# A change to a kernel

A Trainium2 kernel in raw Bass. Each change is traced through the code before it is run; then its result is given, and at the end why.

## The inputs

From the reference program:

~~~python
D_MODEL = 1024
BATCH = 1
SEQ = 512
DEPTH = 1
N_MIXERS = 2
N_META = 16
FOX_HEADS = 16
FOX_HEAD_DIM = D_MODEL // FOX_HEADS
FOX_Q_BLOCK = 128
HGRN_EXPAND = 128
HGRN_HEADS = D_MODEL // HGRN_EXPAND
HGRN_DK = HGRN_EXPAND
HGRN_DV = D_MODEL // HGRN_HEADS
HGRN_CHUNK = 64
FFN_HIDDEN = -(-8 * D_MODEL // (3 * 256)) * 256
N_FOX = (DEPTH + N_MIXERS - 1) // N_MIXERS
N_HGRN = DEPTH // N_MIXERS
EPS = 1e-6
GLA_HEADS = 4
GLA_DK = D_MODEL // 2 // GLA_HEADS
GLA_DV = D_MODEL // GLA_HEADS
GLA_GATE_RANK = 16
GLA_GATE_TAU = 16.0
GLA_CHUNK = 64
GLA_IN = 2 * GLA_HEADS * GLA_DK + GLA_HEADS * GLA_DV + GLA_GATE_RANK + GLA_HEADS * GLA_DV
MLA_HEADS = 8
MLA_NOPE = 128
MLA_ROPE = 64
MLA_V = D_MODEL // MLA_HEADS
MLA_Q_LORA = D_MODEL // 4
MLA_KV_LORA = D_MODEL // 8
MLA_IN = MLA_Q_LORA + MLA_KV_LORA + MLA_ROPE
MLA_SCALE = (MLA_NOPE + MLA_ROPE) ** -0.5
ROPE_THETA = 10000.0
Q_BLOCK = 128
MOE_GROUPS = 8
MOE_PER_GROUP = 8
MOE_EXPERTS = MOE_GROUPS * MOE_PER_GROUP
def setup_inputs(seed=0):
    out = dict(first_inputs(seed))
    for name, value in second_inputs(seed + 1).items():
        if name != "x":
            out[name + "_2"] = value
    return out
def setup_inputs(seed=0):
    import zlib
    import numpy as np
    out = dict(_drawn_inputs(seed))
    spreads = {}
    factors = {'attn_norm': 3.454, 'fox_q_norm': 5.936, 'fox_k_norm': 4.235, 'ffn_norm': 4.125}
    for name, (base, spread) in spreads.items():
        noise = np.random.default_rng([zlib.crc32(name.encode()), seed]).standard_normal(out[name].shape)
        drawn = base * np.exp(spread * noise) if base else spread * noise
        out[name] = __import__('jax').numpy.asarray(drawn.astype(out[name].dtype))
    for name, factor in factors.items():
        out[name] = (out[name] * factor).astype(out[name].dtype)
    return out
~~~

## The kernel

This version passes the check below. Parts that the changes do not touch are left out, as marked.

~~~python
from contextlib import ExitStack
import concourse.bass as bass
from concourse import mybir
F32 = mybir.dt.float32
F32R = mybir.dt.float32r
I32 = mybir.dt.int32
U32 = mybir.dt.uint32
ALU = mybir.AluOpType
ACT = mybir.ActivationFunctionType
AX = mybir.AxisListType.X
P = 128
EPS = 1e-6
NEG = -1e30
W_SLOTS = 2
CK_SLOTS = 4
# ... lines 16 to 18 left out
class Count:
    def __init__(self, eng, sem):
        self.eng, self.sem, self.n = eng, sem, 0
# ... lines 22 to 24 left out
    def wait(self):
        self.eng.wait_ge(self.sem, self.n)
    def link(self, ins):
        self.inc(ins)
        self.wait()
def wait(eng, sem, value):
    if not isinstance(value, int) or value > 0:
        eng.wait_ge(sem, value)
def program(nc, x, meta_tokens, attn_norm, ffn_norm, final_norm, fox_w_in, fox_b_f, fox_q_norm, fox_k_norm,
            fox_w_out, ffn_w_in, ffn_w_out, attn_norm_2, ffn_norm_2, final_norm_2, gla_w_in, gla_w_gate,
            gla_b_gate, gla_out_norm, gla_w_o, moe_w_group, moe_w_expert, moe_w1, moe_w3, moe_w2, out):
    _, SEQ, D = x.shape
    META = meta_tokens.shape[0]
    T = SEQ // P
    KD = D // P
    HEADS = fox_b_f.shape[1]
    HD = D // HEADS
# ... lines 42 to 49 left out
    CH = 64
# ... lines 51 to 65 left out
    with ExitStack() as ctx:
# ... lines 67 to 71 left out
        def bank(b, n=1):
            return ps[:, b * 512:(b + n) * 512]
# ... lines 74 to 78 left out
        xres_t = sb("xres", T * D)
        hT_t, hTr = with_halves("hT", KD * SEQ, 0, KD * SEQ)
        xn_t = sb("xn", T * D)
# ... lines 82 to 86 left out
        qgain = sb("qgain", 1)
        kgain = sb("kgain", 1)
        bf = sb("bf", HEADS)
# ... lines 90 to 92 left out
        tri = sb("tri", P)
        strict = sb("strict", P)
        ones = sb("ones", P)
        amask = sb("amask", P)
        gmask = sb("gmask", P)
        ss = sb("ss", 8)
        rstd = sb("rstd", 8)
        ssq = sb("ssq", 9 * HEADS)
        rsq = sb("rsq", 9 * HEADS)
        zf = sb("zf", 5 * HEADS)
        zt = sb("zt", 5 * HEADS)
        cc = sb("cc", 5 * HEADS)
        ncc = sb("ncc", 5 * HEADS)
# ... lines 106 to 113 left out
        xres = xres_t[:, :].rearrange("p (t d) -> p t d", t=T)
        hT = wring[:, W_SLOTS * 4096:].rearrange("p (k s) -> p k s", k=KD)
        hTh = [hTr[:, k * SEQ:(k + 1) * SEQ] for k in range(KD)]
        xn = xn_t[:, :].rearrange("p (t d) -> p t d", t=T)
# ... lines 118 to 133 left out
        scr = [arena[:, 4096:5120], arena[:, 5120:6144]]
# ... lines 135 to 139 left out
        hTl_first = [bigr[:, (k // 2) * 4 * D + 3 * D + (k % 2) * SEQ:(k // 2) * 4 * D + 3 * D + (k % 2 + 1) * SEQ] for k in range(KD)]
# ... lines 141 to 167 left out
        s_ms = sem("mean_square_ready")
        s_pw = sem("root_taken")
        s_dve = sem("dve_self")
        s_act = sem("act_self")
        s_ss = sem("squares_summed")
        s_xn = sem("normed")
# ... lines 174 to 176 left out
        s_mB = sem("proj_done")
        s_eA = sem("proj_out_act")
        s_eD = sem("proj_out_dve")
# ... lines 180 to 183 left out
        s_sqh = sem("head_squares")
        s_rs = sem("head_rstd")
        s_lf = sem("forget_log")
        s_cps = sem("decay_sums")
        s_c = sem("decay_ready")
# ... lines 189 to 199 left out
        s_res = sem("residual_added")
# ... lines 201 to 203 left out
        s_x2 = sem("x2_ready")
# ... lines 205 to 261 left out
        def add_tile(name, cols, parts, release=None, ends=None):
            w = len(tiles)
            slot = w % W_SLOTS
            k = max(a + n for a, n, _, _ in parts)
            view = wring[:, slot * 4096:slot * 4096 + k * cols].rearrange("p (k n) -> p k n", k=k)
            slot_count[slot] += 16 * len(parts)
            if release is None:
                chunk_at[name] = len(chunks)
                for c in range(k if cols == 512 else 1):
                    chunks.append((name, c) if cols == 512 else (name, None))
                    if ends is None or c < k - 1 and cols == 512:
                        n_ck[0] += 1
                        released.append((s_ck, n_ck[0]))
                    else:
                        released.append(ends)
                release = (s_lo, len(chunks))
            tiles.append((slot, [(view[:, a:a + n, c:c + s.shape[2]], s) for a, n, c, s in parts], release))
            tile_at[name], tile_ready[name] = view, (s_w[slot], slot_count[slot])
        unitsB = []
        for name, c0, n in (("k", D, 2), ("q", 0, 2), ("f", 4 * D, 1), ("v", 2 * D, 2), ("g", 3 * D, 2)):
# ... lines 282 to 288 stand in the diff
                cols = HEADS if name == "f" else 512
                parts = [(0, KD, 0, W0[:, :, c0 + j * 512:c0 + j * 512 + cols])]
                if name == "g":
                    add_tile(f"{name}{j}", cols, parts, release=(s_mg, T * (j + 1)))
                else:
                    add_tile(f"{name}{j}", cols, parts, ends=(s_mB, len(unitsB)))
        attn_end = len(chunks)
# ... lines 296 to 298 left out
        n_ck[0] -= CK_SLOTS - 1
# ... lines 300 to 315 left out
        n_ck[0] -= CK_SLOTS - 1
        unitsG = []
        for name, c0, n in (("a", 2 * QK + D, 1), ("q", 0, 1), ("k", QK, 1), ("v", 2 * QK, 2), ("r", 2 * QK + D + RANK, 2)):
            for j in range(n):
                if name == "a":
                    unitsG.append((name, 0, 0, "D"))
                elif name != "r":
                    for t in range(T):
                        unitsG.append((name, j, t, {"q": "A", "k": "D", "v": "D"}[name]))
# ... lines 325 to 333 left out
        for j in range(2):
            add_tile(f"gwo{j}", 512, [(0, KD, 0, WGO[:, :, j * 512:(j + 1) * 512])],
                     ends=(s_mO, n_out + 4 * (j + 1)))
# ... lines 337 to 342 stand in the diff
        def chunk_views(c):
            name, k = chunks[c]
            src = tile_at[name] if k is None else tile_at[name][:, k, :]
            o = (c % CK_SLOTS) * 1024
# ... lines 347 to 352 left out
        def high_half(act, c):
            name, k = chunks[c]
            src, hi, _ = chunk_views(c)
            if c == chunk_at[name]:
                act.wait_ge(*tile_ready[name])
            if c >= CK_SLOTS:
                act.wait_ge(*released[c - CK_SLOTS])
            if c == attn_end:
# ... lines 361 to 364 left out
        def low_half(pool, c):
            src, hi, lo = chunk_views(c)
            pool.wait_ge(s_hi, c + 1)
            pool.tensor_tensor(lo, src, hi, ALU.subtract).then_inc(s_lo, 1)
# ... lines 369 to 375 left out
        def evacs(units, u):
            return sum(v[3] == units[u][3] for v in units[:u + 1])
# ... lines 378 to 433 left out
        def _(sp):
            for t in range(T):
                sp.dma_start(xres[:, t, :], x[0, t * P:(t + 1) * P, :]).then_inc(s_x[t], 16)
# ... lines 437 to 463 left out
            for t in range(T):
                sp.wait_ge(s_fin, t + 1)
                sp.dma_start(out[0, t * P:(t + 1) * P, :], xres[:, t, :]).then_inc(s_out, 16)
            sp.wait_ge(s_out, 16 * T)
        @block.scalar
        def _(act):
# ... lines 470 to 485 left out
            act.dma_start(gainrow[:, :], final_norm.rearrange("(a n) -> a n", a=1).to_broadcast([P, D])).then_inc(s_row, 16)
            squared = [0]
            def squares(n, t, src, rows=P):
                n = squared[0]
                squared[0] += 1
                wait(act, s_ss, n - 1)
                act.activation(scr[n % 2][0:rows, :], src, ACT.Square, accum_out=ss[0:rows, t:t + 1]).then_inc(s_ss, 1)
# ... lines 493 to 505 left out
            squares(0, T, metax, META)
            high_halves(0, CK_SLOTS, lambda c: None)
            act.wait_ge(s_small, 16 * len(small))
            tp_out(0, gcols[:, 0:KD])
            def headsq(n, src, rows=P):
                if n >= 2:
                    act.wait_ge(s_rs, n - 1)
                act.activation(scr[n % 2][0:rows, :], src, ACT.Square).then_inc(s_sqh, 1)
            def proj_out(tile):
                for u, (name, j, t, eng) in enumerate(unitsB):
                    if eng == "A" and (name, j) == tile:
                        act.wait_ge(s_mB, u + 1)
                        o = {"q": 0, "k": D, "v": 2 * D}[name] + j * 512
                        if t == T:
                            act.copy(mkv[0:META, o - D:o - D + 512], bank(u % 8)[0:META, :]).then_inc(s_eA, 1)
                        else:
                            act.copy(qkvg[:, t, o:o + 512], bank(u % 8)).then_inc(s_eA, 1)
            q_end = chunk_at["f0"] - 1
            def before_chunk(c):
                for tile in (("k", 0), ("k", 1), ("q", 0), ("q", 1), ("v", 0)):
# ... lines 526 to 544 stand in the diff
                if h >= 2 and i == 0:
                    act.wait_ge(s_S, T * (h - 1))
                dst, gain, n = ((QT[h % 2][0:HA, :], qgain, SEQ), (KT[h % 2][0:HA, META:META + SEQ], kgain, SEQ),
                                (KT[h % 2][0:HA, 0:META], kgain, META))[i]
                act.activation(dst, bank(QB)[0:HA, 0:n], ACT.Copy, scale=gain[0:HA, :]).then_inc(s_qkA, 1)
            def exps(s):
# ... lines 551 to 555 left out
                act.activation(Pb[s % 3][:, 0:n], sbank(s, 0, n), ACT.Exp,
                               bias=mxn[:, 64 + s:65 + s], accum_out=rsum[:, s:s + 1]).then_inc(s_exp, 1)
# ... lines 558 to 564 left out
            act.wait_ge(s_rs, 9)
            act.wait_ge(s_c, 1)
# ... lines 567 to 578 left out
            high_halves(attn_end, attn_end + CK_SLOTS, lambda c: None)
            tp_out(1, None)
            def norm(n, done):
                for t in range(T):
                    act.wait_ge(*done(t))
                    squares(n, t, xres[:, t, :])
            high_halves(attn_end + CK_SLOTS, wo_end, lambda c: None)
            norm(2, lambda t: (s_res, 5 + t))
            high_halves(wo_end, wo_end + CK_SLOTS, lambda c: None)
            tp_out(2, gcols[:, KD:2 * KD])
            def silus(c):
                for j in range(FT // 2):
                    if chunk_at[f"in{j}"] + KD - 1 + CK_SLOTS == c:
                        for f in (2 * j, 2 * j + 1):
                            act.wait_ge(s_mH, f + 1)
                            if f >= 2:
# ... lines 595 to 604 stand in the diff
                for u, (name, j, t, eng) in enumerate(unitsG):
                    if name == kind:
                        act.wait_ge(s_mG, u + 1)
                        if name == "q":
                            act.activation(qT[:, t, :], bank(u % 8), ACT.Copy, scale=float(GK) ** -0.5).then_inc(s_gA, 1)
                        else:
                            act.activation(gz[:, t, :], bank(u % 8), ACT.Identity, bias=bgate[:, t:t + 1]).then_inc(s_gA, 1)
            def factors(h):
                act.wait_ge(s_gdv, 3 * h + 1)
                act.activation(tmp1, tmp1, ACT.Exp).then_inc(s_gac, 1)
                act.wait_ge(s_gac, 7 * h + 1)
                act.activation(tmp1, tmp1, ACT.Ln, bias=1.0).then_inc(s_gac, 1)
# ... lines 617 to 619 left out
                act.activation(Ex[0], D1, ACT.Exp, scale=1 / TAU).then_inc(s_gac, 1)
                act.activation(Ex[1], D1, ACT.Exp, scale=-1 / TAU).then_inc(s_gac, 1)
                act.activation(Ex[2], gg[:, h, :], ACT.Exp, scale=1 / TAU).then_inc(s_gac, 1)
                act.activation(Ex[3], D2, ACT.Exp, scale=1 / TAU).then_inc(s_gac, 1)
                act.activation(decay[:, h * NCH:(h + 1) * NCH].rearrange("p (c a) -> p c a", a=1),
                               gg[:, h, :].rearrange("p (c s) -> p c s", c=NCH)[:, :, CH - 1:CH],
                               ACT.Exp, scale=1 / TAU).then_inc(s_gac, 1)
# ... lines 627 to 637 left out
            for t in range(T):
# ... lines 639 to 641 left out
                for h in range(GH):
                    act.wait_ge(s_in, (2 * t + 2) * GH)
                    n = t * GH + h
                    wait(act, s_gss, n - 1)
# ... lines 646 to 650 left out
            for t in range(T):
                act.wait_ge(s_res, 29 + t)
# ... lines 653 to 658 left out
            act.activation(xw[:, T:2 * T], xw[:, T:2 * T], ACT.Exp).then_inc(s_rte, 1)
            def xT_out(b, j):
                act.wait_ge(s_mx1, b + 1)
                wait(act, s_gu, b - 1)
                act.copy(xeT[j % 2].rearrange("p k c -> p (k c)"), bank(j % 2)[:, 0:KD * C]).then_inc(s_mxA, 1)
            def silu(b, j):
                act.wait_ge(s_gu, b + 1)
                wait(act, s_mhid, b - 1)
# ... lines 667 to 696 left out
            for t in range(T):
                act.wait_ge(s_x2, T + t + 1)
                squares(6, t, xres[:, t, :])
        @block.tensor
        def _(pe):
            def transposes(n, ready, added=0):
                if added:
                    pe.wait_ge(s_res, added)
# ... lines 705 to 724 left out
            pe.wait_ge(s_xn, T + 1)
# ... lines 726 to 729 left out
            def free(units, u, sA, sD):
                if u >= 8:
                    v = u - 8
                    pe.wait_ge(sA if units[v][3] == "A" else sD, evacs(units, v))
            def project(units, first, name, j, n, hTl, moving, sA, sD, done):
                mine = [u for u, v in enumerate(units) if v[:2] == (name, j)]
                tile = ("g" if n else "") + f"{name}{j}"
                for k in range(KD):
# ... lines 738 to 740 left out
                    for u in mine:
                        t = units[u][2]
                        if k == 0:
                            free(units, u, sA, sD)
# ... lines 745 to 747 left out
                            last = three(bank(u % 8)[0:P if t < T else META, :], x, w, k == 0, k == KD - 1)
                        else:
                            last = three(bank(u % 8), cut(w, t * P, (t + 1) * P), (hTh[k], hTl[k]), k == 0, k == KD - 1)
                        if k == KD - 1:
# ... lines 752 to 758 stand in the diff
                u = [v[0] for v in unitsB].index("f")
                w = chunk("f0", None)
                free(unitsB, u, s_eA, s_eD)
                for t in range(T + 1):
                    for k in range(KD):
                        x = (hTh[k][:, t * P:(t + 1) * P], hTl_first[k][:, t * P:(t + 1) * P]) if t < T else (hTm_h[:, k, :], hTm_l[:, k, :])
                        last = three(bank(u % 8)[0:P if t < T else META, t * HEADS:(t + 1) * HEADS], x,
                                     tuple(v[:, k, :] for v in w), k == 0, k == KD - 1)
                last.then_inc(s_mB, 1)
            def banks_free(units, sA, sD):
# ... lines 769 to 786 stand in the diff
                    pe.wait_ge(s_stage, h + 1)
                wait(pe, s_qkA, 3 * h + i)
                if i == 2:
                    last = pe.transpose(bank(QB)[0:HA, 0:META], kam[h % 2][0:META, :], ident[0:META, 0:META])
# ... lines 791 to 815 left out
            def pv(s):
                h, i = divmod(s, T)
                pe.wait_ge(s_ptA, s + 1)
                wait(pe, s_o, s)
# ... lines 820 to 825 left out
            def gate_step(s):
# ... lines 827 to 831 left out
                if k == 0:
                    wait(pe, s_eg, g)
# ... lines 834 to 882 left out
            for f0, f1 in halves:
                for i in range(f0 // 2, f1 // 2):
                    for k in range(KD):
# ... lines 886 to 888 left out
                        if k == 0:
                            if i == 1:
                                pe.wait_ge(s_tpD, 3 * KD + 1)
                            elif 2 * i - f0 < 4 and f0:
                                pe.wait_ge(s_res, 8 + (2 * i - f0) * 2 + 4)
# ... lines 894 to 934 left out
            for c in range(NCH):
                t, r = divmod(c, 2)
                rows = slice(r * CH, (r + 1) * CH)
                for h in range(GH):
                    if c < NCH - 1:
                        if c >= 1:
                            pe.wait_ge(s_S2, (c - 1) * GH + (h | 1) + 1)
                        pe.matmul(ubank(h, c), kst[rows, h, t, :],
                                  gv[rows, t, h * GV:(h + 1) * GV], start=True, stop=True).then_inc(s_U, 1)
# ... lines 944 to 954 left out
                    for n in (2 * (c * GH + h), 2 * (c * GH + h) + 1):
# ... lines 956 to 959 left out
                        if k == 0:
                            wait(pe, s_er, u - 1)
# ... lines 962 to 997 left out
            def A(b, j, n):
                pe.wait_ge(s_xe[j % 4], n)
                wait(pe, s_mxA, b - 1)
                tokens(j, j % 4)
            def gate_up(j, slot):
                w13, _ = eslot(slot)
# ... lines 1004 to 1009 left out
            def B(b, j, n_w):
                pe.wait_ge(s_ew[j], n_w)
                pe.wait_ge(s_mxA, b + 1)
                wait(pe, s_mhid, b - 1)
# ... lines 1014 to 1020 left out
            def Ct(b, j):
                pe.wait_ge(s_mhid, b + 1)
                wait(pe, s_mhTe, b)
# ... lines 1024 to 1031 left out
            def Dy(b, j):
                pe.wait_ge(s_mhTe, b + 1)
                wait(pe, s_myA, b - 1)
                wait(pe, s_myD, b - 1)
# ... lines 1036 to 1067 left out
        def _(dve):
            me = Count(dve, s_dve)
            roots = Count(dve, s_ms)
            def rms_scale(dst, src, n):
                roots.inc(dve.tensor_scalar(dst, src, 1.0 / n, EPS, ALU.mult, ALU.add))
                dve.wait_ge(s_pw, roots.n)
            def tp_out(n, gain):
                for k in range(KD):
                    dve.wait_ge(s_tpA, KD * n + k + 1)
                    lo = (hTl_later if n else hTl_first)[k]
                    if gain is not None:
                        dve.scalar_tensor_tensor(out=lo, in0=bank(k), scalar=gain[:, k:k + 1], in1=hTh[k], op0=ALU.mult,
# ... lines 1080 to 1094 stand in the diff
            dve.wait_ge(s_small, 16 * 9)
            tp_out(0, gcols[:, 0:KD])
            dve.wait_ge(s_tp, KD + 1)
            me.link(dve.tensor_tensor(hTm, bank(0)[:, 0:KD * META].rearrange("p (k s) -> p k s", k=KD),
                                      gcols[:, 0:KD].unsqueeze(2).to_broadcast([P, KD, META]), ALU.mult))
            me.link(dve.tensor_copy(hTm_h, hTm))
# ... lines 1101 to 1141 stand in the diff
                i = s % T
                n = META + P * (i + 1)
                dve.wait_ge(s_S, s + 1)
                me.link(dve.tensor_tensor(sbank(s, n - P, n), sbank(s, n - P, n), amask[:, :], ALU.add))
                me.link(dve.tensor_reduce(mxn[:, s:s + 1], sbank(s, 0, n), AX, ALU.max))
                dve.tensor_scalar(mxn[:, 64 + s:65 + s], mxn[:, s:s + 1], -1.0, None, ALU.mult).then_inc(s_mx, 1)
            def attn_out(s):
                h, i = divmod(s, T)
                me.link(dve.reciprocal(rinv[:, s:s + 1], rsum[:, s:s + 1]))
                dve.wait_ge(s_pv, s + 1)
                dve.tensor_scalar(xn[:, i, h * HD:(h + 1) * HD], bank(OB)[:, 0:HD], rinv[:, s:s + 1], None, ALU.mult).then_inc(s_o, 1)
            def gate_out(g):
# ... lines 1154 to 1167 stand in the diff
            gate_out(2 * T - 1)
            dve.wait_ge(s_o, NS)
            for t in range(T):
                dve.wait_ge(s_sig, t + 1)
                dve.tensor_tensor(xn[:, t, :], xn[:, t, :], qkvg[:, t, 3 * D:], ALU.mult).then_inc(s_og, 1)
            tp_out(1, None)
            def residual(base, norm, swap=0):
                for j in range(2):
                    for t in range(T):
                        dve.wait_ge(s_mO, base + j * T + t + 1)
                        d = xres[:, t, j * 512:(j + 1) * 512]
                        dve.tensor_tensor(d, d, bank(4 * (j ^ swap) + t), ALU.add).then_inc(s_res, 1)
                        if j and t and norm:
                            norm(t - 1)
                if norm:
                    norm(T - 1)
            def norm_tile(n_ss, n_res):
                def norm(t):
                    dve.wait_ge(s_res, n_res + T + t + 1)
                    dve.wait_ge(s_ss, n_ss + t + 1)
                    rms_scale(rstd[:, t:t + 1], ss[:, t:t + 1], D)
                    dve.tensor_scalar(xn[:, t, :], xres[:, t, :], rstd[:, t:t + 1], None, ALU.mult).then_inc(s_xn, 1)
                return norm
            residual(0, norm_tile(5, 0))
            tp_out(2, gcols[:, KD:2 * KD])
            def hidden_values(f0, f1):
                for f in range(f0, f1):
                    dve.wait_ge(s_silu, f + 1)
                    wait(dve, s_act, f - 1)
                    dve.tensor_tensor(prod[f % 2], sg[f % 2], bank((2 * f + 1) % 8), ALU.mult).then_inc(s_hid, 1)
                    dve.wait_ge(s_hid, f + 1)
                    me.link(dve.tensor_copy(act_h[f - f0], prod[f % 2]))
                    dve.tensor_tensor(act_l[f - f0], prod[f % 2], act_h[f - f0], ALU.subtract).then_inc(s_act, 1)
# ... lines 1201 to 1215 stand in the diff
                    if (name, j) != (kind, jj):
                        continue
                    dve.wait_ge(s_mG, u + 1)
                    b = bank(u % 8)
                    if name == "a":
                        dve.tensor_copy(alrT[0:RANK, :], b[0:RANK, :]).then_inc(s_gD, 1)
                    elif name == "k":
# ... lines 1223 to 1225 left out
            def logs(h):
# ... lines 1227 to 1230 left out
                me.link(dve.scalar_tensor_tensor(out=gz[:, h, :], in0=gz[:, h, :], scalar=0.0, in1=tmp1, op0=ALU.min, op1=ALU.subtract))
                me.link(dve.tensor_tensor_scan(gg[:, h, :], reset[:, :], gz[:, h, :], 0.0, ALU.mult, ALU.add))
                g3 = gg[:, h, :].rearrange("p (c s) -> p c s", c=NCH)
                dve.tensor_tensor(D1.rearrange("p (c s) -> p c s", c=NCH), g3, g3[:, :, CH // 2:CH // 2 + 1].to_broadcast([P, NCH, CH]),
                                  ALU.subtract).then_inc(s_gdv, 1)
                dve.tensor_tensor(D2.rearrange("p (c s) -> p c s", c=NCH), g3[:, :, CH - 1:CH].to_broadcast([P, NCH, CH]), g3,
                                  ALU.subtract).then_inc(s_gdv, 1)
            gla_proj_out("a", 0)
            zl = max(u for u, v in enumerate(unitsG) if v[0] == "z")
            dve.wait_ge(s_gA, evacs(unitsG, zl))
# ... lines 1241 to 1250 left out
            for h in range(GH):
                dve.wait_ge(s_gU, 2 * h + 2)
                dve.tensor_tensor(atm[:, h, :, :], bank(4 + h).rearrange("p (t s) -> p t s", t=T),
                                  gmask[:, :].unsqueeze(1).to_broadcast([P, T, P]), ALU.mult).then_inc(s_atm, 1)
# ... lines 1255 to 1263 left out
            for c in range(NCH):
                if c < NCH - 1:
                    for h in range(GH):
# ... lines 1267 to 1273 left out
                        else:
                            dve.scalar_tensor_tensor(out=St[:, h, (c + 1) % 2, :], in0=St[:, h, c % 2, :],
                                                     scalar=decay[:, h * NCH + c:h * NCH + c + 1], in1=u,
                                                     op0=ALU.mult, op1=ALU.add).then_inc(s_S2, 1)
# ... lines 1278 to 1281 left out
            def moe_input(t):
                dve.wait_ge(s_row2, 16)
                dve.wait_ge(s_res, 24 + T + t + 1)
                dve.wait_ge(s_ss, 17 + t + 1)
# ... lines 1286 to 1301 left out
            me.wait()
            for t in range(T):
                me.inc(dve.max_index(gi_u[:, t * 8:t * 8 + 8], gm8[:, t, :], lg[:, t, 0:GROUPS]))
            me.wait()
# ... lines 1306 to 1312 left out
            me.wait()
# ... lines 1314 to 1316 left out
            me.wait()
            dve.tensor_tensor(xw[:, T:2 * T], em8[:, :, 1], em8[:, :, 0], ALU.subtract).then_inc(s_oh, 1)
# ... lines 1319 to 1321 left out
            dve.tensor_tensor(ohs, oh[0], oh[1], ALU.add).then_inc(s_oh, 1)
# ... lines 1323 to 1334 left out
            me.wait()
# ... lines 1336 to 1347 left out
            me.wait()
# ... lines 1349 to 1369 left out
            me.wait()
            dve.memset(ovf[0:1, 0:1], 0.0).then_inc(s_tabs, 1)
            def hid(b, j):
                dve.wait_ge(s_msl, b + 1)
                wait(dve, s_mhT, b - 1)
# ... lines 1375 to 1385 left out
            def hT_out(b, j):
                dve.wait_ge(s_mhT, b + 1)
                wait(dve, s_my, b - 1)
# ... lines 1389 to 1412 left out
            for t in range(T):
# ... lines 1414 to 1416 left out
                dve.scalar_tensor_tensor(out=xres[:, t, :], in0=yv[:, 1, t, :], scalar=gates[:, T + t:T + t + 1], in1=xres[:, t, :],
                                         op0=ALU.mult, op1=ALU.add).then_inc(s_x2, 1)
            for t in range(T):
                dve.wait_ge(s_x2, T + t + 1)
                dve.wait_ge(s_ss, 21 + t + 1)
# ... lines 1422 to 1425 left out
        def _(pool):
# ... lines 1427 to 1434 left out
            me.wait()
# ... lines 1436 to 1438 left out
            me.inc(pool.affine_select(out=tri[:, :], in_=tri[:, :], compare_op=ALU.is_ge, fill=0.0, base=0,
# ... lines 1440 to 1446 left out
            me.wait()
            me.inc(pool.memset(gmask[0:CH, CH:P], 0.0))
            me.wait()
            pool.memset(ss[:, 7:8], 0.0).then_inc(s_cst, 1)
            rooted = Count(pool, s_pw)
            def root(v):
                pool.wait_ge(s_ms, rooted.n + 1)
                rooted.inc(pool.tensor_tensor(v, v, half[0:v.shape[0], 0:v.shape[1]], ALU.pow))
            def row_roots():
                for t in range(T):
                    root(rstd[:, t:t + 1])
            row_roots()
            root(rstd[0:META, T:T + 1])
# ... lines 1460 to 1466 stand in the diff
                me.inc(pool.memset(qa[b][:, :, HD:HD + 1], 1.0))
                me.inc(pool.memset(ka[b][:, :, HD + 1:HA], 1.0))
# ... lines 1469 to 1474 stand in the diff
            c3 = cc[:, 0:T * H].rearrange("p (t h) -> p t h", t=T)
            n3 = ncc[:, 0:T * H].rearrange("p (t h) -> p t h", t=T)
            for h in range(H):
# ... lines 1478 to 1480 left out
                pool.tensor_tensor(qa[b][:, :, 0:HD], qkvg[:, :, h * HD:(h + 1) * HD],
                                   rq[:, :, h:h + 1].to_broadcast([P, T, HD]), ALU.mult)
                pool.tensor_copy(qa[b][:, :, HD + 1:HA], c3[:, :, h:h + 1])
                pool.tensor_tensor(ka[b][:, :, 0:HD], qkvg[:, :, D + h * HD:D + (h + 1) * HD],
                                   rk_[:, :, h:h + 1].to_broadcast([P, T, HD]), ALU.mult)
                pool.tensor_copy(ka[b][:, :, HD:HD + 1], n3[:, :, h:h + 1])
                pool.tensor_tensor(kam[b][0:META, 0:HD], mkv[0:META, h * HD:(h + 1) * HD],
                                   rsq[0:META, 8 * H + h:8 * H + h + 1].to_broadcast([META, HD]), ALU.mult)
                pool.tensor_copy(kam[b][0:META, HD:HD + 1], ncc[0:META, T * H + h:T * H + h + 1]).then_inc(s_stage, 1)
# ... lines 1490 to 1497 stand in the diff
            pool.wait_ge(s_tp, KD * 4 + 1)
            me.link(pool.memset(reset[:, :], 1.0))
            pool.memset(reset[:, :].rearrange("p (c s) -> p c s", c=NCH)[:, :, 0:1], 0.0).then_inc(s_reset, 1)
            kl = max(u for u, v in enumerate(unitsG) if v[0] == "k")
            ends = [ffn_end + c for c in F_POOL] + [gla_end]
            for h in range(GH):
                low_halves(ends[h - 1] if h else ffn_end + CK_SLOTS, ends[h])
                if h == 0:
                    pool.wait_ge(s_gD, evacs(unitsG, kl))
# ... lines 1507 to 1509 left out
                me.wait()
                pool.tensor_tensor(qT[:, h, :], qT[:, h, :], Ex[0], ALU.mult)
                pool.tensor_tensor(kT[:, h, :], kT[:, h, :], Ex[1], ALU.mult).then_inc(s_gpl, 1)
            for t in range(T):
                pool.wait_ge(s_er, 2 * t + 2)
                v = gr[:, t, :].rearrange("p (h n) -> p h n", h=GH)
                pool.tensor_tensor(v, v, outn[:, :].unsqueeze(1).to_broadcast([P, GH, GV]), ALU.mult).then_inc(s_gr, 1)
                root(ssg[:, 32 + t * GH:32 + (t + 1) * GH])
            low_halves(gla_end, len(chunks))
            row_roots()
            for t in range(T):
                pool.wait_ge(s_hnrow, t + 1)
                pool.dma_start(hn_dram[t * P:(t + 1) * P, :], xn[:, t, :]).then_inc(s_hnd, 16)
            pool.dma_start(gainrow[:, :], final_norm_2.rearrange("(a n) -> a n", a=1).to_broadcast([P, D])).then_inc(s_row2, 16)
# ... lines 1524 to 1532 left out
            pool.tensor_scalar(ovc, ovc, 0.5, None, ALU.add).then_inc(s_cst, 1)
# ... lines 1534 to 1541 left out
            def gather(b, j, n):
                j = j % 4
                wait(pool, s_mx1, b - 3)
# ... lines 1545 to 1608 left out
def kernel(**inputs):
# ... lines 1610 to 1615 left out
    for name in _INS:
        a = _np.ascontiguousarray(inputs[name])
        arrays[f"in_{name}_dram"] = a
        args.append(nc.dram_tensor(f"in_{name}_dram", a.shape, _mybir.dt.from_np(a.dtype), kind="ExternalInput").ap())
    args.append(nc.dram_tensor("out_0_dram", inputs["x"].shape, _mybir.dt.float32, kind="ExternalOutput").ap())
# ... lines 1621 to 1623 left out
~~~

## The check

Each version is built for the chip and then run in the instruction-level simulator with its race detector on. The run must end, and the outputs must be finite and agree with the reference within bounds. A version can fail by a data race, a semaphore race, a deadlock, NaN or inf, wrong values, a read of memory that it has not written, or a refusal by the build. The simulator fills memory that was never written with NaN and refuses most reads of bytes that still belong to an earlier tile.

## Change 1, to the kernel above

~~~diff
--- before.py
+++ after.py
@@ -282,7 +282,9 @@
             for j in range(n):
                 if name == "f":
                     unitsB.append((name, j, 0, "D"))
-                else:
+                elif name == "v" and j == 1:
+                    unitsB.append(("c", 0, 0, "D"))
+                if name != "f":
                     for t in range(T + (name in "kv")):
                         if name != "g":
                             unitsB.append((name, j, t, "AD"[t % 2]))
@@ -337,6 +339,7 @@
         NR = GROUPS + EXPERTS
         add_tile("rt", NR, [(0, KD, 0, moe_w_group[0].rearrange("(k p) n -> p k n", p=P)),
                             (0, KD, GROUPS, moe_w_expert[0].rearrange("(k p) n -> p k n", p=P))], release=(s_rt, 1))
+        NORMS = [(0, 0)] + [v for t in range(1, T) for v in ((0, t), (1, t - 1))] + [(1, T - 1)]
         def last_together(end):
             for c in range(end - CK_SLOTS, end):
                 released[c] = released[end - 1]
@@ -526,19 +529,21 @@
                     if chunk_at[f"{tile[0]}{tile[1]}"] + KD - 1 + CK_SLOTS == c:
                         proj_out(tile)
                 n = c - (q_end + CK_SLOTS + 1)
+                if n == 1:
+                    act.wait_ge(s_lf, 1)
+                    act.activation(zt[:, :], zt[:, :], ACT.Exp).then_inc(s_lf, 1)
+                    act.wait_ge(s_lf, 2)
+                    act.activation(zt[:, :], zt[:, :], ACT.Ln, bias=1.0).then_inc(s_lf, 1)
                 if n == 0:
                     act.wait_ge(s_eA, sum(v[3] == "A" and v[0] in "qk" for v in unitsB))
                     act.wait_ge(s_eD, sum(v[3] == "D" and v[0] in "qk" for v in unitsB))
+                n = c - (q_end + CK_SLOTS + 4)
                 if 0 <= n < 2 * T:
                     headsq(n, qkvg[:, n % T, n // T * D:(n // T + 1) * D])
                 elif n == 2 * T:
                     headsq(n, mkv[0:META, 0:D], META)
             high_halves(CK_SLOTS, attn_end, before_chunk)
             proj_out(("v", 1))
-            act.wait_ge(s_lf, 1)
-            act.activation(zt[:, :], zt[:, :], ACT.Exp).then_inc(s_lf, 1)
-            act.wait_ge(s_lf, 2)
-            act.activation(zt[:, :], zt[:, :], ACT.Ln, bias=1.0).then_inc(s_lf, 1)
             NS = HEADS * T
             def qk_out(h, i):
                 act.wait_ge(s_qkt, 3 * h + i + 1)
@@ -595,10 +600,12 @@
                                 act.wait_ge(s_hid, f - 1)
                             act.activation(sg[f % 2], bank((2 * f) % 8), ACT.Silu).then_inc(s_silu, 1)
             high_halves(wo_end + CK_SLOTS, ffn_end, silus)
-            norm(3, lambda t: (s_res, 21 + t))
-            for t in range(T):
-                act.wait_ge(s_x2, t + 1)
-                squares(4, t, xres[:, t, :])
+            for second, t in NORMS:
+                if second:
+                    act.wait_ge(s_x2, t + 1)
+                else:
+                    act.wait_ge(s_res, 21 + t)
+                squares(3 + second, t, xres[:, t, :])
             high_halves(ffn_end, ffn_end + CK_SLOTS, lambda c: None)
             tp_out(3, gcols[:, 2 * KD:3 * KD])
             def gla_proj_out(kind):
@@ -752,7 +759,24 @@
                             last.then_inc(done, 1)
                     if k < KD - 1:
                         last.then_inc(s_ck, 1)
-            for name, j in (("k", 0), ("k", 1), ("q", 0), ("q", 1), ("f", 0), ("v", 0), ("v", 1)):
+            def cumulated():
+                pe.wait_ge(s_lf, 4)
+                u = [v[0] for v in unitsB].index("c")
+                free(unitsB, u, s_eA, s_eD)
+                b = bank(u % 8)
+                H = HEADS
+                for t in range(T):
+                    o = b[:, t * H:(t + 1) * H]
+                    pe.matmul(o, ones[0:META, :], zf[0:META, T * H:(T + 1) * H], start=True, stop=False)
+                    for j in range(t):
+                        pe.matmul(o, ones[:, :], zf[:, j * H:(j + 1) * H], start=False, stop=False)
+                    pe.matmul(o, tri[:, :], zf[:, t * H:(t + 1) * H], start=False, stop=True)
+                pe.matmul(b[0:META, T * H:(T + 1) * H], tri[0:META, 0:META], zf[0:META, T * H:(T + 1) * H],
+                          start=True, stop=True).then_inc(s_mB, 1)
+            for name, j in (("k", 0), ("k", 1), ("q", 0), ("q", 1), ("f", 0), ("v", 0), ("c", 0), ("v", 1)):
+                if name == "c":
+                    cumulated()
+                    continue
                 if name != "f":
                     project(unitsB, (name, j) == ("k", 0), name, j, 0, hTl_first, True, s_eA, s_eD, s_mB)
                     continue
@@ -769,18 +793,6 @@
                 pe.wait_ge(sA, sum(v[3] == "A" for v in units))
                 pe.wait_ge(sD, sum(v[3] == "D" for v in units))
             banks_free(unitsB, s_eA, s_eD)
-            pe.wait_ge(s_lf, 4)
-            b = bank(0)
-            H = HEADS
-            for t in range(T):
-                o = b[:, t * H:(t + 1) * H]
-                pe.matmul(o, ones[0:META, :], zf[0:META, T * H:(T + 1) * H], start=True, stop=False)
-                for j in range(t):
-                    pe.matmul(o, ones[:, :], zf[:, j * H:(j + 1) * H], start=False, stop=False)
-                pe.matmul(o, tri[:, :], zf[:, t * H:(t + 1) * H], start=False, stop=True)
-            pe.matmul(b[0:META, T * H:(T + 1) * H], tri[0:META, 0:META], zf[0:META, T * H:(T + 1) * H],
-                      start=True, stop=True).then_inc(s_cps, 1)
-            pe.wait_ge(s_c, 1)
             NS = HEADS * T
             def qk(h, i):
                 if i == 0:
@@ -1080,15 +1092,15 @@
                                                  op1=ALU.subtract).then_inc(s_tpD, 1)
                     else:
                         dve.tensor_tensor(lo, bank(k), hTh[k], ALU.subtract).then_inc(s_tpD, 1)
-            def whole_hT(lows):
-                for k in range(KD):
+            def whole_hT(lows, which=range(KD)):
+                for k in which:
                     dve.tensor_tensor(hT[:, k, :], hTh[k], lows[k], ALU.add).then_inc(s_hf, 1)
-            def normed(n_ss):
-                for t in range(T):
-                    dve.wait_ge(s_ss, n_ss + t + 1)
-                    rms_scale(rstd[:, t:t + 1], ss[:, t:t + 1], D)
-                    dve.tensor_scalar(xn[:, t, :], xres[:, t, :], rstd[:, t:t + 1], None, ALU.mult).then_inc(s_xn, 1)
-            normed(0)
+            def normed_tile(t, n_ss):
+                dve.wait_ge(s_ss, n_ss)
+                rms_scale(rstd[:, t:t + 1], ss[:, t:t + 1], D)
+                dve.tensor_scalar(xn[:, t, :], xres[:, t, :], rstd[:, t:t + 1], None, ALU.mult).then_inc(s_xn, 1)
+            for t in range(T):
+                normed_tile(t, t + 1)
             dve.wait_ge(s_ss, T + 1)
             rms_scale(rstd[0:META, T:T + 1], ss[0:META, T:T + 1], D)
             dve.tensor_scalar(metan, metax, rstd[0:META, T:T + 1], None, ALU.mult).then_inc(s_xn, 1)
@@ -1101,41 +1113,43 @@
             dve.tensor_tensor(hTm_l, hTm, hTm_h, ALU.subtract).then_inc(s_tpD, 1)
             H = HEADS
             me.link(dve.memset(zf[:, :], 0.0))
+            me.link(dve.memset(qgain[HD:P, :], 1.0))
+            me.link(dve.memset(kgain[HD:P, :], 1.0))
+            me.link(dve.tensor_scalar(qgain[0:HD, :], qgain[0:HD, :], float(HD) ** -0.5, None, ALU.mult))
             for u, (name, j, t, eng) in enumerate(unitsB):
-                if eng == "D":
-                    dve.wait_ge(s_mB, u + 1)
-                    b = bank(u % 8)
-                    if name == "f":
-                        dve.tensor_tensor(zf[0:META, T * H:], b[0:META, T * H:(T + 1) * H], bf[0:META, :], ALU.add)
-                        dve.tensor_tensor(zf[:, 0:T * H].rearrange("p (t h) -> p t h", t=T), b[:, 0:T * H].rearrange("p (t h) -> p t h", t=T),
-                                          bf[:, :].unsqueeze(1).to_broadcast([P, T, H]), ALU.add).then_inc(s_eD, 1)
-                        dve.wait_ge(s_eD, evacs(unitsB, u))
-                        dve.scalar_tensor_tensor(out=zt[:, :], in0=zf[:, :], scalar=-1.0, in1=zf[:, :], op0=ALU.mult, op1=ALU.min).then_inc(s_lf, 1)
-                        for n in range(9):
-                            rows = P if n < 8 else META
-                            dve.wait_ge(s_sqh, n + 1)
-                            dve.tensor_reduce(ssq[0:rows, n * H:(n + 1) * H], scr[n % 2][0:rows, :].rearrange("p (h d) -> p h d", h=H),
-                                              AX, ALU.add).then_inc(s_rs, 1)
-                        continue
+                if eng != "D":
+                    continue
+                dve.wait_ge(s_mB, u + 1)
+                b = bank(u % 8)
+                if name == "f":
+                    dve.tensor_tensor(zf[0:META, T * H:], b[0:META, T * H:(T + 1) * H], bf[0:META, :], ALU.add)
+                    dve.tensor_tensor(zf[:, 0:T * H].rearrange("p (t h) -> p t h", t=T), b[:, 0:T * H].rearrange("p (t h) -> p t h", t=T),
+                                      bf[:, :].unsqueeze(1).to_broadcast([P, T, H]), ALU.add).then_inc(s_eD, 1)
+                    dve.wait_ge(s_eD, evacs(unitsB, u))
+                    dve.scalar_tensor_tensor(out=zt[:, :], in0=zf[:, :], scalar=-1.0, in1=zf[:, :], op0=ALU.mult, op1=ALU.min).then_inc(s_lf, 1)
+                    dve.wait_ge(s_lf, 3)
+                    dve.scalar_tensor_tensor(out=zf[:, :], in0=zf[:, :], scalar=0.0, in1=zt[:, :], op0=ALU.min, op1=ALU.subtract).then_inc(s_lf, 1)
+                elif name == "c":
+                    n = T * H
+                    me.link(dve.memset(cc[:, :], 0.0))
+                    dve.tensor_copy(cc[:, 0:n], b[:, 0:n])
+                    dve.tensor_copy(cc[0:META, n:], b[0:META, n:n + H]).then_inc(s_eD, 1)
+                    dve.wait_ge(s_eD, evacs(unitsB, u))
+                    dve.tensor_scalar(ncc[:, :], cc[:, :], -1.0, None, ALU.mult).then_inc(s_c, 1)
+                    for n in range(9):
+                        rows = P if n < 8 else META
+                        dve.wait_ge(s_sqh, n + 1)
+                        dve.tensor_reduce(ssq[0:rows, n * H:(n + 1) * H], scr[n % 2][0:rows, :].rearrange("p (h d) -> p h d", h=H),
+                                          AX, ALU.add).then_inc(s_rs, 1)
+                    dve.wait_ge(s_rs, 9)
+                    rms_scale(rsq[:, 0:8 * H], ssq[:, 0:8 * H], HD)
+                    rms_scale(rsq[0:META, 8 * H:], ssq[0:META, 8 * H:], HD)
+                else:
                     o = {"q": 0, "k": D, "v": 2 * D}[name] + j * 512
                     if t == T:
                         dve.tensor_copy(mkv[0:META, o - D:o - D + 512], b[0:META, :]).then_inc(s_eD, 1)
                     else:
                         dve.tensor_copy(qkvg[:, t, o:o + 512], b).then_inc(s_eD, 1)
-            dve.wait_ge(s_rs, 9)
-            rms_scale(rsq[:, 0:8 * H], ssq[:, 0:8 * H], HD)
-            rms_scale(rsq[0:META, 8 * H:], ssq[0:META, 8 * H:], HD)
-            me.link(dve.memset(qgain[HD:P, :], 1.0))
-            me.link(dve.memset(kgain[HD:P, :], 1.0))
-            me.link(dve.tensor_scalar(qgain[0:HD, :], qgain[0:HD, :], float(HD) ** -0.5, None, ALU.mult))
-            dve.wait_ge(s_lf, 3)
-            dve.scalar_tensor_tensor(out=zf[:, :], in0=zf[:, :], scalar=0.0, in1=zt[:, :], op0=ALU.min, op1=ALU.subtract).then_inc(s_lf, 1)
-            dve.wait_ge(s_cps, 1)
-            n = T * H
-            me.link(dve.memset(cc[:, :], 0.0))
-            me.link(dve.tensor_copy(cc[:, 0:n], bank(0)[:, 0:n]))
-            me.link(dve.tensor_copy(cc[0:META, n:], bank(0)[0:META, n:n + H]))
-            dve.tensor_scalar(ncc[:, :], cc[:, :], -1.0, None, ALU.mult).then_inc(s_c, 1)
             NS = HEADS * T
             dve.wait_ge(s_cst, 1)
             def rowmax(s):
@@ -1154,14 +1168,15 @@
                 j, t = divmod(g, T)
                 dve.wait_ge(s_mg, g + 1)
                 dve.tensor_copy(qkvg[:, t, 3 * D + j * 512:3 * D + (j + 1) * 512], bank(GB)).then_inc(s_eg, 1)
-            dve.wait_ge(s_mB, len(unitsB))
-            whole_hT(hTl_first)
             rowmax(0)
+            whole_hT(hTl_first, range(1))
             for s in range(NS):
                 if s % KD == 0 and s:
                     gate_out(s // KD - 1)
                 if s + 1 < NS:
                     rowmax(s + 1)
+                if s + 1 < KD:
+                    whole_hT(hTl_first, range(s + 1, s + 2))
                 if s:
                     attn_out(s - 1)
             attn_out(NS - 1)
@@ -1201,15 +1216,17 @@
             def second_input(t):
                 dve.wait_ge(s_row, 16)
                 dve.wait_ge(s_res, 16 + T + t + 1)
-                dve.wait_ge(s_ss, 9 + t + 1)
+                dve.wait_ge(s_ss, 10 + NORMS.index((0, t)))
                 rms_scale(rstd[:, t:t + 1], ss[:, t:t + 1], D)
                 dve.scalar_tensor_tensor(out=xres[:, t, :], in0=xres[:, t, :], scalar=rstd[:, t:t + 1], in1=gainrow[:, :],
                                          op0=ALU.mult, op1=ALU.mult).then_inc(s_x2, 1)
+                if t:
+                    normed_tile(t - 1, 10 + NORMS.index((1, t - 1)))
             hidden_values(*halves[0])
             residual(8, None)
             hidden_values(*halves[1])
             residual(16, second_input, 1)
-            normed(13)
+            normed_tile(T - 1, 10 + NORMS.index((1, T - 1)))
             tp_out(3, gcols[:, 2 * KD:3 * KD])
             def gla_proj_out(kind, jj):
                 for u, (name, j, t, eng) in enumerate(unitsG):
@@ -1460,7 +1477,7 @@
             def low_halves(first, end):
                 for c in range(first, end):
                     low_half(pool, c)
-            low_halves(0, attn_end)
+            low_halves(0, attn_end - 1)
             H = HEADS
             pool.wait_ge(s_rs, 9)
             for b in range(2):
@@ -1469,6 +1486,8 @@
                 me.inc(pool.memset(kam[b][0:META, HD + 1:HA], 1.0))
             root(rsq[:, 0:8 * H])
             root(rsq[0:META, 8 * H:])
+            low_halves(attn_end - 1, attn_end)
+            rooted.wait()
             pool.wait_ge(s_c, 1)
             rq = rsq[:, 0:4 * H].rearrange("p (t h) -> p t h", t=T)
             rk_ = rsq[:, 4 * H:8 * H].rearrange("p (t h) -> p t h", t=T)
@@ -1490,8 +1509,8 @@
             low_halves(attn_end, wo_end)
             row_roots()
             low_halves(wo_end, ffn_end)
-            row_roots()
-            row_roots()
+            for _, t in NORMS:
+                root(rstd[:, t:t + 1])
             low_halves(ffn_end, ffn_end + CK_SLOTS)
             pool.wait_ge(s_x2, T)
             pool.dma_start(gainrow[:, :], ffn_norm_2.to_broadcast([P, D])).then_inc(s_row2, 16)
~~~

### Trace

**Step 1. The hunks.**
1. `unitsB` gains `("c",0,0,"D")` before the v1 units.
2. New list `NORMS`.
3. ACT: Exp/Ln on `zt` move to one chunk hook; `headsq` moves three chunks later.
4. ACT: `squares` for the norm after the FFN (`final_norm`) and the second input norm interleave by `NORMS`.
5. PE: `cumulated()` between v0 and v1, signalling `s_mB`.
6. PE: the old block, its `s_cps` increment and the `s_c` wait go.
7. DVE: `whole_hT` by piece; `normed_tile`.
8. DVE: qgain/kgain work moves up; the last `zf` step and the `cc`, `ncc`, `rsq` work move into the unit loop, and the `ssq` work moves from unit f to unit c.
9. DVE: the `s_mB` wait goes; `whole_hT` pieces run inside attention.
10. DVE: `second_input` also calls `normed_tile(t - 1, ...)`.
11. Pool: the last low half moves behind the roots; `rooted.wait()` added; roots follow `NORMS`.

**Step 2. Unit numbers.** T=4, KD=8. k0 is 0-4, k1 5-9, q0 10-13, q1 14-17, f 18, v0 19-23, c 24, v1 25-29, 30 in all. Chunks: k0 0-7, k1 8-15, q0 16-23, q1 24-31, f 32, v0 33-40, v1 41-48; `attn_end`=49. `ends=(s_mB, len(unitsB))` gives 19 for f, 24 for v0 and 30 for v1, so c's increment (25) is counted. Unit c lies in bank 0, whose last unit is 16. `free` waits for its ACT copy, made in the hook at chunk 35. v1 takes banks 1-5.

**Step 3. Does the forget chain close?** `q_end`=31, so the eA/eD waits fall at chunk 36 and Exp/Ln at 37. DVE sets `s_lf`=1 after f, for which chunk 32 is already out. ACT makes it 2 and 3, each behind a wait. DVE waits 3 and makes 4, and `cumulated` waits 4. Each value has one possible maker. `zf` is complete at 4, and `ones` and `tri` precede Pool's low halves, which PE waited for.

**Step 4. Can `headsq` lock against unit c?** `headsq(0..8)` falls at chunks 39-47. `headsq(2)`, at 41, needs `s_rs`>=1, which DVE gives inside c. That needs v0 finished on PE, with chunks up to 40, already split before hook 41 (the loop body of `high_halves` is left out; its callback name says before). PE's c needs nothing from v1.
For v1, `free` at unit 27 needs unit 19's ACT copy, made at hook 44 (33+7+4). Chunks 41-43 need releases 37-39, all from v0, so hook 44 is reached; chunk 44 waits `s_mB`>=24. Chunk 45 waits for v1's k=0, whose other frees are 17, 18, 20 and 21: the D ones come before c on DVE. Chunks 46 and 47 follow, and `headsq(8)` at 47 closes DVE's ninth reduction. No cycle.

**Step 5. Pool.** It makes low halves 0-47, waits `s_rs`>=9, then takes two roots. DVE issues exactly two `rms_scale` calls there, so `s_ms` and `s_pw` agree. Low half 48 needs only `s_hi`>=49, and ACT's path to chunk 48 needs no v1 evacuation by DVE. Formerly `s_c` came after the roots and covered `rsq`; it no longer does, and `rooted.wait()` covers it. q and k are covered by `s_rs`=9, whose squares follow ACT's eA and eD waits.

**Step 6. `cc` and `ncc`.** Two copies run with only the second signalled, then `wait_ge(s_eD, 12)`. The count is 8 from k/q, f, two from v0, and c: 12. The Trainium skill's page on PSUM calls the VectorE queue strict FIFO, and its VectorE page names a semaphore as one cure for a stale read after write; the wait on the later instruction supplies one. `qgain` is changed after `tp_out(0)`, which follows ACT's wait for all small loads, and ACT's wait on `s_c` covers its later read. `whole bank 0` is free again through `banks_free`, which now counts c.

**Step 7. The removed `s_c` wait on PE.** The first `qk(h, 0)` waits `s_stage`, and Pool issues the stage after its own `s_c` wait. Covered. `s_cps` has neither user left.

**Step 8. `whole_hT` late.** Piece 0 follows `rowmax(0)`, which waits `s_S`>=1, after `banks_free` on PE, so `s_mB`=30 is implied. Pieces 1-7 run at s=0..6. `hTl_first[k]` is the gate slice t=k//2, j=k%2; the first overwriter is `gate_out(0)` at s=8. Closed. PE's `gate_step` waits for `hT` in lines left out. Piece k follows `rowmax(k)`, so a per-piece wait with scores(s) ahead of `gate_step(s)` holds. A wait for all eight at step 0 would not. `s_hf` is incremented per piece, which fits the former.

**Step 9. `NORMS`.** It is (0,0),(0,1),(1,0),(0,2),(1,1),(0,3),(1,2),(1,3). `s_ss` stands at 5+4=9 before it, so entry i ends at 10+i. DVE runs si0, si1, nt0, si2, nt1, si3, nt2, nt3: the same order, and Pool's roots too. Last trip: nt3 waits 17, and `moe_input` goes on from 17+t+1. ACT's (0,1) needs `s_res`>=22, added before `second_input(0)`; (1,0) needs `s_x2`>=1, given before nt0. No cycle. The rewrite of `ss[:, t]` waits `s_x2`, after DVE's read of it, and nt's read of the rewritten `xres` is ordered through `s_x2`, then `s_ss`.

**Step 10. Early `s_xn`.** nt0 now signals before the add for j=1, t=3, which reads bank 4*(1^1)+3 = 3. Could PE's fourth transposes overwrite bank 3 first? If the loop takes bank by bank over all t, bank 3 needs nt3, after every add. If it takes t by t, `transposes(n, ready, added)` with `pe.wait_ge(s_res, added)` must be given 24. Body and call are left out. The first interleaved norm (`norm_tile` in `residual(0)`) has the same need, and the parameter exists for it; whether the fourth call passes it is open. As to `xn`, nt0 writes it while PE may still multiply t=3 out of `act_h`/`act_l`; `xn_t` is a plain `sb` tensor, with no printed sharing with them.

**Step 11. Weighing.** Every printed count and order agrees: units, `s_lf`, `s_rs`, roots, `s_ss`. The open places are the `s_hf` wait and the fourth transposes' `added`. The riskiest new access is that early transpose against DVE's read of bank 3; `pe.wait_ge(s_res, added)` closes it if the call supplies the count. Were it absent, a data race would be met first. A pass is the likelier forecast.

Verdict before the run: it passes the check (chance of passing: 72 in 100).

### Result

The version passed the check.

## Why change 1 passed

A near version failed with a data race:

~~~text
RaceCondition: Single-core race (core 0)
READ(rsq) without proper synchronization with prior op WRITE(rsq) which is Pool instruction #80, but this READ is only synchronized with Pool instructions through #79.
Prior Instruction I-9491 :  PL TensorTensor wait:S[mean_square_ready]>=7 out=[dt.float32@rsq_set+128:[[144, 16], [1, 16]]] in=[dt.float32@rsq_set+128:[[144, 16], [1, 16]], dt.float32@half_set:[[144, 16], [1, 16]]] op=AluOpType.pow  update:S[root_taken]++1
Current Instruction I-9499 :  PL TensorTensor out=[dt.float32@arena_set+1056:[[6144, 16], [1, 64]]] in=[dt.float32@mkv_set:[[2048, 16], [1, 64]], dt.float32@rsq_set+128:[[144, 16], [0, 64]]] op=AluOpType.mult 
~~~

From that version to this one:

~~~diff
--- before.py
+++ after.py
@@ -1488,4 +1488,5 @@
             root(rsq[0:META, 8 * H:])
             low_halves(attn_end - 1, attn_end)
+            rooted.wait()
             pool.wait_ge(s_c, 1)
             rq = rsq[:, 0:4 * H].rearrange("p (t h) -> p t h", t=T)
~~~

The easiest place to break was Pool's read of the meta rows of `rsq` in attention staging. Previously DVE issued both `rms_scale` calls on `rsq` before `ncc`'s `.then_inc(s_c, 1)`. Each call ends in `dve.wait_ge(s_pw, roots.n)`, so Pool's `pool.wait_ge(s_c, 1)` also proved both roots complete. The change moves the `s_c` increment ahead of both calls, so that proof is gone.

Root counts: four tiles and the meta row make 5, and the two `rsq` roots are 6 and 7. The sixth is still proved. DVE sends the seventh `s_ms` only after `s_pw` reaches 6, and `root` waits for that. Nothing orders the seventh except `rooted.wait()`, which waits for `s_pw` >= 7.

The near version differs by that line alone. Its message names the writer as the pow with `wait:S[mean_square_ready]>=7`, Pool instruction #80, and the reader as the multiply of `mkv` by `rsq`, synchronized only through #79.

The rule that a Pool read after a Pool write needs proper synchronization comes from the message. The Trainium skill's GPSIMD page says that completion does not hold back the next Pool instruction.

The trace in hindsight. Step 5 decided it: "it no longer does, and `rooted.wait()` covers it." The near version confirms exactly that.

The unit, chunk, `s_lf`, `s_eD` and `NORMS` counts recompute as written. Two doubts rested on left-out lines: how PE waits on `s_hf` (step 8), and the `added` value of the fourth transposes (step 10). The pass settles both for the simulator: no deadlock and no race on bank 3 was reported. It does not show which unseen line provides this, and a chip run is not run.

Step 11 named the bank 3 access the riskiest; the near version's failure was at the place that step 5 had closed.

To carry over. When a semaphore increment moves ahead of work it used to follow, list everything of that work that its waiters relied on it to prove, including a same-engine Pool write and read, and find another completion wait or an explicit drain for each.
